# A change to a kernel

A Trainium2 kernel in raw Bass. Each change is traced through the code before it is run; then its result is given, and at the end why.

## The inputs

From the reference program:

~~~python
D_MODEL = 1024
BATCH = 1
SEQ = 512
DEPTH = 2
N_MIXERS = 2
N_SSD_LAYERS = (DEPTH + 1) // 2
N_HGRN_LAYERS = DEPTH // 2
SSD_EXPAND = 2
SSD_D_INNER = SSD_EXPAND * D_MODEL
SSD_HEAD_DIM = 64
SSD_N_HEADS = SSD_D_INNER // SSD_HEAD_DIM
SSD_N_GROUPS = 4
SSD_HEADS_PER_GROUP = SSD_N_HEADS // SSD_N_GROUPS
SSD_D_STATE = 128
SSD_CONV_WIDTH = 4
SSD_CHUNK = 128
SSD_BC_DIM = SSD_N_GROUPS * SSD_D_STATE
SSD_CONV_DIM = SSD_D_INNER + 2 * SSD_BC_DIM
SSD_IN_DIM = SSD_D_INNER + SSD_CONV_DIM + SSD_N_HEADS
HGRN_EXPAND = 128
HGRN_N_HEADS = D_MODEL // HGRN_EXPAND
HGRN_HEAD_V = D_MODEL // HGRN_N_HEADS
HGRN_CHUNK = 64
HGRN_IN_DIM = 4 * D_MODEL
D_FF = 4 * D_MODEL
PLE_DIM = 256
DEEPNORM_ALPHA = (2.0 * DEPTH) ** 0.25
DEEPNORM_BETA = (8.0 * DEPTH) ** -0.25
LN_EPS = 1e-5
RMS_EPS = 1e-5
DEPTH_2 = 1
N_MEM = 256
MIX_WIDTH = D_MODEL
MEM_HEADS = 4
MEM_WIDTH = MIX_WIDTH // 4
MEM_HEAD_DIM = MEM_WIDTH // MEM_HEADS
MAIN_WIDTH = MIX_WIDTH - MEM_WIDTH
MLA_HEADS = 12
def setup_inputs(seed=0):
    out = dict(first_inputs(seed))
    for name, value in second_inputs(seed + 1).items():
        if name != "x":
            out[name + "_2"] = value
    return out
def setup_inputs(seed=0):
    import zlib
    import numpy as np
    out = dict(_drawn_inputs(seed))
    spreads = {}
    factors = {'ssd_conv_b': 6.378,
     'ssd_d': 8.0,
     'ssd_norm_w': 8.0,
     'hgrn_norm_w': 8.0,
     'norm_g_l0_2': 8.0,
     'q_norm_g_l0_2': 8.0,
     'kv_norm_g_l0_2': 8.0,
     'mem_norm_g_l0_2': 8.0,
     'final_norm_g_2': 2.785}
    for name, (base, spread) in spreads.items():
        noise = np.random.default_rng([zlib.crc32(name.encode()), seed]).standard_normal(out[name].shape)
        drawn = base * np.exp(spread * noise) if base else spread * noise
        out[name] = __import__('jax').numpy.asarray(drawn.astype(out[name].dtype))
    for name, factor in factors.items():
        out[name] = (out[name] * factor).astype(out[name].dtype)
    return out
~~~

## The kernel

This version passes the check below. Parts that the changes do not touch are left out, as marked.

~~~python
from contextlib import ExitStack
import numpy as np
import concourse.bass as bass
from concourse import mybir
ALU = mybir.AluOpType
ACT = mybir.ActivationFunctionType
AX = mybir.AxisListType
F32 = mybir.dt.float32
I32 = mybir.dt.int32
F32R = mybir.dt.float32r
ds = bass.ds
P = 128
T = 512
NT = T // P
D = 1024
KD = D // P
HALF = 512
NHALF = D // HALF
DEPTH = 2
ALPHA = (2.0 * DEPTH) ** 0.25
LN_EPS = 1e-5
RMS_EPS = 1e-5
EPS = 1e-6
ARENA = 29920
DFF = 4 * D
KF = DFF // P
PLE = 256
KP = PLE // P
S_IN = 2 * D
S_HEADS, S_P, S_GROUPS, S_N = 32, 64, 4, 128
S_HPG = S_HEADS // S_GROUPS
# ... lines 32 to 37 left out
KS = S_IN // P
# ... lines 39 to 58 left out
B_G, B_B, B_SN, B_NG, B_MG, B_QG, B_KG, B_HG = 0, 32, 64, 80, 88, 96, 99, 101
B_ROWS = 102
# ... lines 61 to 81 left out
class Banks:
    def __init__(self):
        self.before = [0] * 8
        self.table = {}
    def stage(self, stage, uses, turns=1):
        per = [0] * 8
        for name, b in uses:
            self.table[stage, name] = (b, self.before[b] + per[b], b)
            per[b] += 1
        for name, b in uses:
            bank, first, _ = self.table[stage, name]
            self.table[stage, name] = (bank, first, per[bank])
        for b in range(8):
            self.before[b] += per[b] * turns
    def at(self, stage, name, i=0):
        bank, first, per = self.table[stage, name]
        return bank, first + i * per
def first_and_last(k, n):
    return {"start": k == 0, "stop": k == n - 1}
def build(nc, x, p, cst, par_a, par_b, w_ssd, w_dt, dt_bias, a_log, d_skip, w_ssd_out, w_hgrn, w_hgrn_out,
          ln_g, ln_b, w_mlp1, w_mlp2, w_gate, w_proj, mem, pos, w_mla, w_uq, w_ukv, w_mem, w_mla_out, fin_g, out):
    with ExitStack() as ctx:
# ... lines 104 to 111 left out
        rn = sb("rn", [P, NT, D])
        fT = sb("fT", [P, KD, T])
        fT_base = nc.sbuf_base - 4 * KD * T
# ... lines 115 to 118 left out
        col_b = sb("col_b", [P, B_ROWS])
        eps_h = sb("eps_h", [P, 1])
        pT = sb("pT", [P, DEPTH, KP, T])
# ... lines 122 to 125 left out
        arena = sb("arena", [P, ARENA])
        arena_base = nc.sbuf_base - 4 * ARENA
        psum = ctx.enter_context(nc.psum_tensor("psum", [P, 8, HALF], F32))
        tri = con[:, C_TRI:C_TRI + P]
        ones = con[:, C_ONE:C_ONE + P]
        at = [0]
        def carve(*shape):
            n = int(np.prod(shape))
            assert at[0] + n <= ARENA, (at[0], n)
            v = arena[:, at[0]:at[0] + n]
            at[0] += n
            if len(shape) == 2:
                v = v.rearrange("p (a b) -> p a b", a=shape[0])
# ... lines 139 to 160 stand in the diff
        da = carve(NT, S_HEADS)
        acs = carve(NT, S_HEADS)
        tot = carve(NT, S_HEADS)
# ... lines 164 to 188 stand in the diff
            return nc.alloc_sbuf_tensor_at(name, [P, *shape], F32R, offset=base)
        in_hi, in_lo = over("in_hi", fT_base, KD, T), over("in_lo", res_base, KD, T)
        bc_lo = over("bc_lo", gb_base, KD, 256)
# ... lines 192 to 197 stand in the diff
                return z_his[g % 2], z_lo
            first = {"bc": 2 * (g % 2), "x01": 1, "x23": 2 - 2 * (g % 2)}[unit]
# ... lines 200 to 203 left out
        w_hi, w_lo = part("w_hi", 17920, KD, HALF), part("w_lo", 22016, KD, HALF)
# ... lines 205 to 207 left out
        at[0] = 0
# ... lines 209 to 215 left out
        at[0] = 9728
# ... lines 217 to 230 left out
        at[0] = 0
# ... lines 232 to 241 left out
        at[0] = at_pre
# ... lines 243 to 250 left out
        at[0] = max(at[0], at_post)
# ... lines 252 to 266 left out
        units_begun = sem("units_begun")
        blocks_begun = sem("blocks_begun")
        high_made = sem("high_made")
        low_made = sem("low_made")
        input_high = sem("input_high")
        input_low = sem("input_low")
        bank_full = [sem(f"bank_full{b}") for b in range(8)]
        bank_free = [sem(f"bank_free{b}") for b in range(8)]
        con_in = sem("con_in")
        x_in = [sem(f"x_in{t}") for t in range(NT)]
        p_in = sem("p_in")
# ... lines 278 to 287 left out
        def sig(name):
            if name not in named:
                named[name] = sem(name)
            return named[name]
        banks = Banks()
# ... lines 293 to 307 stand in the diff
            banks.stage(stage, [(t, t) for t in range(NT)], NHALF)
        def mlp_banks(i):
            banks.stage(f"mlp{i}", [((kind, m), 4 * (u % 2) + m) for u, kind in enumerate(MLP_UNITS) for m in range(4)], QUARTERS)
            norm_banks(f"norm{i}1", 0)
# ... lines 312 to 319 stand in the diff
        banks.stage("hgrn", [(n, b) for n, b in (("q", 0), ("f", 1), ("vg0", 2), ("vg1", 3))]
# ... lines 321 to 346 left out
        out_banks("mla_out")
# ... lines 348 to 354 stand in the diff
            n_units += n
# ... lines 356 to 358 left out
        def slot_of(stage, n=0):
            return slots[(unit0[stage] + n) % 2]
        def as_k(s, cols=HALF):
            return s[:, 0:4096 // cols * cols].rearrange("p (k n) -> p k n", n=cols)
        LAND = 4 * 16
        def landed(pe, stage, n=0, i=0, per=0):
            u = unit0[stage] + n
            pe.wait_ge(units_landed[u % 2], LAND * (u // 2 + 1) + i * (LAND * (per // 2)))
        def wait_taken(eng, stage, name, i=0):
            b, n = banks.at(stage, name, i)
            eng.wait_ge(bank_free[b], n + 1)
        def wait_full(eng, stage, name, i=0):
            b, n = banks.at(stage, name, i)
            eng.wait_ge(bank_full[b], n + 1)
            return b
        def wait_filled_before(eng, stage, name, i=0):
# ... lines 375 to 377 left out
        def by_block(ap, t=NT):
            return ap.rearrange("p (t l) -> p t l", t=t)
        block = ctx.enter_context(nc.Block())
        @block.sync
        def _(sp):
            def slot_free(stage, n=0, i=0, per=0):
                u = unit0[stage] + n
# ... lines 385 to 392 stand in the diff
                    sp.sem_inc(sig("slot_given"), 1)
                elif u >= 2:
                    sp.wait_ge(units_begun, u + i * per)
                    sp.sem_inc(sig("slot_given"), 1)
                return slots[u % 2], units_landed[u % 2]
            def load(view, w, stage, n=0, i=0, per=0):
                s, done = slot_free(stage, n, i, per)
                nk = view[1]
                dst = s[:, 0:nk * view[2]].rearrange("p (k n) -> p k n", k=nk)
# ... lines 402 to 415 left out
            def load_bc(g):
                for n, c0 in enumerate((S_B, S_C)):
                    sp.dma_start(bc_w[:, :, n * P:(n + 1) * P], w3[:, :, c0 + g * S_N:c0 + (g + 1) * S_N]).then_inc(bc_in, 16)
# ... lines 419 to 423 left out
            for dst, src in ((dbias, dt_bias), (aneg, a_log), (dskip, d_skip)):
                sp.dma_start(dst, src.partition_broadcast(P)).then_inc(ssd_small_in, 16)
            sp.dma_start(s_par[0:A_ROWS, 0, :], par_a).then_inc(par_in, 16)
            sp.dma_start(s_par[0:B_ROWS, 1, :], par_b).then_inc(par_in, 16)
            load_half(0, 0, S_X)
# ... lines 429 to 436 stand in the diff
            for h in range(NHALF):
# ... lines 438 to 445 stand in the diff
            def load_mlp(i):
                def up(j, n, q):
                    load((P, KD, HALF), rows_cols(w_mlp1[i], 0, (q + j) * (2 * HALF) + n * HALF, HALF), f"mlp{i}", 4 * j + n, q, 4)
# ... lines 449 to 454 stand in the diff
                    down(1, q)
# ... lines 456 to 459 left out
            def load_ple(i):
# ... lines 461 to 463 left out
                dst = s[:, 0:KP * D].rearrange("p (k n) -> p k n", k=KP)
# ... lines 465 to 508 left out
        def _(pe):
            def claim(stage, name, i=0):
                b, n = banks.at(stage, name, i)
                if not isinstance(n, int) or n > 0:
                    pe.wait_ge(bank_free[b], n)
                return b
            def turn(b, cols, src, kp=P, mp=P):
                return pe.transpose(psum[0:mp, b, cols:cols + kp], src, con[0:kp, C_ID:C_ID + kp])
# ... lines 517 to 524 left out
            def norm_turns(stage, after):
                n = norms[0]
                norms[0] += 1
                for t in range(NT):
                    if after is not None:
                        after(t)
                    if t > 0:
                        turn_rows(stage, rn, t - 1, norm_ready, NT * n + t)
                return lambda: turn_rows(stage, rn, NT - 1, norm_ready, NT * (n + 1))
# ... lines 534 to 568 left out
            def decay_sums():
                pe.wait_ge(sig("da_ready"), 1)
                for name, left in (("acs", tri), ("tot", ones)):
                    b = claim("dt", name)
# ... lines 573 to 578 stand in the diff
                def feature_block(name, unit, hi_lo, col, waits):
# ... lines 580 to 601 left out
                def z_tile(t):
                    b = claim(stage, ("z", t))
                    tokens = slice(t * P, (t + 1) * P)
                    for k in range(KD):
# ... lines 606 to 609 left out
                        if t == 0 and k == 0:
                            m.then_inc(units_begun, 1)
# ... lines 612 to 614 left out
                    turn_dt()
# ... lines 616 to 628 stand in the diff
                    m = pe.matmul(psum[:, b, t * P:(t + 1) * P], BT[:, t * P:(t + 1) * P], CT[:, t * P:(t + 1) * P],
                                  start=True, stop=True)
                m.then_inc(bank_full[b], 1)
                b = claim(stage, "BT")
# ... lines 633 to 642 stand in the diff
                x_turn(2)
                spread_sums(6)
                z_tile(1)
                x_turn(3)
# ... lines 647 to 652 stand in the diff
                        pe.wait_ge(sig("xw_ready"), g * 4 + 4)
                    b = claim(stage, ("st", c))
                    pe.matmul(psum[:, b, :], Btok[:, c, :], xw[:, c, :], start=True, stop=True).then_inc(bank_full[b], 1)
# ... lines 656 to 672 left out
            def turn_p():
                pe.wait_ge(p_in, 16 * DEPTH)
                for i in range(DEPTH):
                    for k in range(KP):
                        b = claim("p_turn", ("p", i, k))
                        for t in range(NT):
                            m = turn(b, t * P, s_p[i][:, t, k * P:(k + 1) * P])
# ... lines 680 to 698 stand in the diff
                    landed(pe, stage, h * n_units_ + n)
                    w = as_k(slot_of(stage, h * n_units_ + n))
                    def tile(t, n=n, last=last, w=w):
                        b = t if n else claim(stage, t, h)
                        for k in range(KD):
                            m = pe.matmul(psum[:, b, :], left(n * KD + k, t), w[:, k, :],
                                          start=(n == 0 and k == 0), stop=(last and k == KD - 1))
                            if t == 0 and k == 0:
                                m.then_inc(units_begun, 1)
                        if last:
                            m.then_inc(bank_full[b], 1)
                    if last:
# ... lines 711 to 729 stand in the diff
                    if begins:
                        pe.wait_ge(low_made, first + (k + 1) + i * (per * KD))
                    if ready:
# ... lines 733 to 749 stand in the diff
                def up(n, q, cols=None, **part):
# ... lines 751 to 754 left out
                def down(h, q, **results):
                    times_parts(stage, 2 + h, lambda t, k: (hid_hi[:, k, t * P:(t + 1) * P], hid_lo[:, k, t * P:(t + 1) * P],
                                                            w_hi[:, k, :], w_lo[:, k, :]),
                                lambda t: (stage, (MLP_UNITS[2 + h], t), q), q, 4,
                                ready=None if h else lambda k: pe.wait_ge(sig("hidden_low"), (KF * i + k + 1) + q * KD), **results)
# ... lines 760 to 765 stand in the diff
# ... lines 766 to 1050 left out
        def _(act):
            def full(stage, name, i=0):
                return wait_full(act, stage, name, i)
            def turned_out(stage, t, gain=None, bias=None, name=lambda t, h: (t, h), half=0):
# ... lines 1055 to 1058 left out
                for c in range(4):
                    k = 4 * half + c
                    src, dst, g = psum[:, b, c * P:(c + 1) * P], fT[:, k, t * P:(t + 1) * P], col_b[:, gain + k:gain + k + 1]
# ... lines 1062 to 1101 left out
            act.activation(ecs, acs, ACT.Exp)
# ... lines 1103 to 1108 stand in the diff
                    act.drain()
                    b = full(stage, name)
                    act.activation(cv[:, n % 3, :], psum[:, b, :], ACT.Identity,
                                   scale=col_a[:, blk + A_CW + 3 * CONV_BLOCKS:blk + A_CW + 3 * CONV_BLOCKS + 1],
                                   bias=col_a[:, blk + A_CB:blk + A_CB + 1]).then_inc(sig("conv_begun"), 1)
# ... lines 1114 to 1116 left out
                def exp_diff(j):
# ... lines 1118 to 1124 left out
                    act.activation(Mh[:, j, :], Mh[:, j, :], ACT.Exp, scale=-1.0).then_inc(sig("exp_ready"), 1)
                def x_out(m):
                    b = full(stage, ("xt", m))
                    act.copy(xr[:, :, m * P:(m + 1) * P], by_block(psum[:, b, :])).then_inc(bank_free[b], 1)
                conv_start(0, "B", g + 16)
# ... lines 1130 to 1147 stand in the diff
                x_out(1)
# ... lines 1149 to 1157 left out
                for t in range(NT):
                    b = full(stage, ("z", t))
                    act.activation(zs[:, t, :], psum[:, b, :], ACT.Silu).then_inc(bank_free[b], 1)
# ... lines 1161 to 1185 stand in the diff
                u = part0[stage] + n
                for k in range(KD):
                    if follows:
                        act.wait_ge(blocks_begun, (u - 1) * KD + (k + 2) + i * (per * KD))
                    act.copy(w_hi[:, k, :], as_k(slot_of(stage, n))[:, k, :]).then_inc(high_made, 1)
# ... lines 1191 to 1195 left out
            def norm(stage=None, gain=None, bias=None, parts=False, meanwhile=None, before_last=None):
# ... lines 1197 to 1240 left out
            def ple(i):
                split_high(f"gate{i}", 1)
                for h in range(NHALF):
# ... lines 1244 to 1250 stand in the diff
                cols = slice(c * P, (c + 1 + (c == 2)) * P)
                act.copy(w_hi[:, :, cols], as_k(slot_of("hgrn", par))[:, :, cols]).then_inc(sig("cols_high"), 1)
# ... lines 1253 to 1278 left out
            def ends(par, h):
# ... lines 1280 to 1431 left out
        def _(dve):
            def full(stage, name, i=0):
                return wait_full(dve, stage, name, i)
# ... lines 1435 to 1457 left out
            def ssd_low(g, unit):
                hi, lo = ssd_parts(g, unit)
                raw = {"bc": bc_w, "x01": as_k(slots[0])[:, :, 0:256], "x23": as_k(slots[0])[:, :, 256:512],
                       "z": as_k(slots[1])}[unit]
                step = 1 if unit == "z" else 2
                for n in range(KD // step):
                    ks = slice(step * n, step * n + step)
                    dve.wait_ge(sig("ssd_high"), ssd_split(g, unit, n))
                    dve.tensor_tensor(lo[:, ks, :], raw[:, ks, :], hi[:, ks, :].bitcast(F32),
                                      ALU.subtract).then_inc(sig("ssd_low"), 1)
# ... lines 1468 to 1492 left out
            dve.tensor_tensor(decay_end, tot, acs, ALU.subtract).then_inc(sig("sums_ready"), 1)
            ssd_low(0, "x01")
# ... lines 1495 to 1500 stand in the diff
                    dve.wait_ge(sig("conv_begun"), g * 6 + (n + 1))
# ... lines 1502 to 1513 left out
                def x_dt(m):
                    wait_taken(dve, stage, ("xt", m))
                    dst = xdt[:, :, m * P:(m + 1) * P].rearrange("p t (h d) -> p t h d", h=2)
                    src = xr[:, :, m * P:(m + 1) * P].rearrange("p t (h d) -> p t h d", h=2)
                    h = g * S_HPG + 2 * m
                    dve.tensor_tensor(dst, src, dt_all[:, :, h:h + 2].unsqueeze(3)
                                      .broadcast_to([P, NT, 2, S_P]), ALU.mult).then_inc(sig("xdt_ready"), 1)
# ... lines 1521 to 1537 stand in the diff
                    ssd_low(g + 1, "bc")
# ... lines 1539 to 1545 left out
                for c in range(NT - 1):
# ... lines 1547 to 1551 left out
                    if c:
                        dve.tensor_tensor(prev[:, c, :], prev[:, c, :], psum[:, b, :], ALU.add).then_inc(bank_free[b], 1)
# ... lines 1554 to 1559 stand in the diff
                        dve.drain()
                    b = full(stage, ("yd", c))
                    dve.tensor_tensor(ybuf, psum[:, b, :], xr[:, c, :], ALU.add).then_inc(bank_free[b], 1)
                    if c:
# ... lines 1564 to 1567 left out
                        dve.drain()
# ... lines 1569 to 1603 stand in the diff
                    dve.bn_stats(st6[:, t, h, :], src[:, h * HALF:(h + 1) * HALF])
# ... lines 1605 to 1611 left out
            def norm(t, src, dst, eps, centred, gain=None):
# ... lines 1613 to 1623 left out
            def split_low(stage, n=0, i=0, per=0):
                first = (part0[stage] + n) * KD
                for k in range(KD):
                    dve.wait_ge(high_made, first + (k + 1) + i * (per * KD))
                    dve.tensor_tensor(w_lo[:, k, :], as_k(slot_of(stage, n))[:, k, :], w_hi[:, k, :].bitcast(F32),
                                      ALU.subtract).then_inc(low_made, 1)
# ... lines 1630 to 1634 left out
            def add_and_norm(add, meanwhile=None, before_last=None):
# ... lines 1636 to 1648 left out
                input_parts(NT - 1)
# ... lines 1650 to 1656 stand in the diff
                    dve.scalar_tensor_tensor(rn[:, t, cols], res[:, t, cols], ALPHA, psum[:, b, :], ALU.mult, ALU.add)\
                        .then_inc(bank_free[b], 1)
                for t in range(NT):
# ... lines 1660 to 1665 stand in the diff
                def hidden(n, q):
                    def low(c):
                        dve.wait_ge(sig("hidden_high"), (KF * i + 4 * n + c + 1) + q * KD)
                        dve.tensor_tensor(hid_lo[:, 4 * n + c, :], sq[:, c % 3, :], hid_hi[:, 4 * n + c, :].bitcast(F32),
                                          ALU.subtract).then_inc(sig("hidden_low"), 1)
# ... lines 1671 to 1678 left out
                def add(t, h, q):
# ... lines 1680 to 1702 left out
                add_and_norm(lambda t: add(t, 1, q),
                             before_last=lambda: split_low(f"gate{i}"))
            def ple(i):
                split_low(f"gate{i}", 1)
                dve.wait_ge(res_ready, NT * (2 * i + 2))
                for t in range(NT):
                    for h in range(NHALF):
                        cols = slice(h * HALF, (h + 1) * HALF)
                        b = full(f"proj{i}", (h, t))
                        wait_taken(dve, f"gate{i}", (h, t))
# ... lines 1713 to 1719 stand in the diff
                dve.wait_ge(sig("cols_high"), h * 3 + (c + 1))
                cols = slice(c * P, (c + 1 + (c == 2)) * P)
                dve.tensor_tensor(w_lo[:, :, cols], as_k(slot_of("hgrn", par))[:, :, cols], w_hi[:, :, cols].bitcast(F32),
                                  ALU.subtract).then_inc(sig("cols_low"), 1)
# ... lines 1724 to 1743 left out
            def from_middle(par, h, n):
                half = 64 >> n
# ... lines 1746 to 2102 left out
~~~

## The check

Each version is built for the chip and then run in the instruction-level simulator with its race detector on. The run must end, and the outputs must be finite and agree with the reference within bounds. A version can fail by a data race, a semaphore race, a deadlock, NaN or inf, wrong values, a read of memory that it has not written, or a refusal by the build. The simulator fills memory that was never written with NaN and refuses most reads of bytes that still belong to an earlier tile. The race detector takes semaphore waits and drains, with what follows from them, as order. Queue order serves between TensorE's matmuls and transposes, except in the row-tile case below; on another engine it does not order a compute instruction's write after an earlier compute instruction's read, whatever the distance. It also counts as data races, when nothing orders them, two engines on one PSUM bank and 32-partition quadrant, reads included; two matmuls from different row tiles of one tiling mode into one bank and quadrant; and two Pool instructions in which different Q7 cores both read or both write the same 16 partitions, the cores being counted from each operand's start partition. A wait on an engine's compute instruction covers its earlier compute instructions. Most reads of SBUF or PSUM bytes last written under another tensor's name are refused, padding included.

## Change 1, to the kernel above

~~~diff
--- before.py
+++ after.py
@@ -139,22 +139,24 @@
             if len(shape) == 3:
                 v = v.rearrange("p (a b c) -> p a b c", a=shape[0], b=shape[1])
             return v
-        s_par = carve(2, P)
-        at[0] = 0
+        xdt = carve(NT, HALF)
+        xw = carve(NT, HALF)
+        xr = carve(NT, HALF)
+        zs = carve(NT, HALF)
+        prev = carve(NT - 1, HALF)
+        yT_b = carve(KD, T)
+        yT_a = carve(KD, T)
+        assert at[0] == 17920
+        ring_first = at[0]
+        at[0] += 3 * KD * 256
+        cv = carve(3, T)
         BT = carve(T)
+        assert at[0] == 26112
         CT = carve(T)
         Btok = carve(NT, P)
         CBm = carve(NT, P)
-        cv = carve(3, T)
-        xr = carve(NT, HALF)
-        xdt = carve(NT, HALF)
-        xw = carve(NT, HALF)
-        Mh = carve(S_HPG, T)
-        zs = carve(NT, HALF)
-        prev = carve(NT - 1, HALF)
         ybuf = carve(HALF)
         yoff = carve(HALF)
-        y_hi = carve(2, S_IN)
         small = carve(5, S_HEADS)
         dbias, aneg, dskip, dtmp, _ = [small[:, n, :] for n in range(5)]
         dt_all = carve(NT, S_HEADS)
@@ -164,25 +166,18 @@
         decay_end = carve(NT, S_HEADS)
         ecs = carve(NT, S_HEADS)
         edec = carve(NT, S_HEADS)
+        ssq = carve(S_GROUPS, NT)
+        srs = carve(2, S_GROUPS, NT)
         sp1, sp2 = [zs[:, 1, n * P:(n + 1) * P].rearrange("p (t h) -> p t h", t=NT) for n in range(2)]
-        ssq = carve(NT, S_GROUPS)
-        srs = carve(2, NT * S_GROUPS)
-        ring_first = at[0]
-        at[0] += 3 * KD * 256
-        assert at[0] <= ARENA, at[0]
         wdt = xw[:].rearrange("p t d -> p (t d)")[:, 0:KD * P].rearrange("p (k n) -> p k n", k=KD)
-        xw_first, xdt_first = 3584 + 2 * 2048, 3584 + 2048
+        xdt_first, xw_first = 0, 2048
         dtT = zs[:, 0, :]
-        s_p = [arena[:, ring_first + i * NT * PLE:ring_first + (i + 1) * NT * PLE].rearrange("p (t n) -> p t n", t=NT)
+        s_par = prev[:, 0, 0:2 * P].rearrange("p (a n) -> p a n", a=2)
+        s_p = [arena[:, 26112 + i * NT * PLE:26112 + (i + 1) * NT * PLE].rearrange("p (t n) -> p t n", t=NT)
                for i in range(DEPTH)]
-        y_lo = rn[:].rearrange("p t d -> p (t d)").rearrange("p (t d) -> p t d", t=2)
-        ys = [y_lo[:, 0, :], y_lo[:, 1, :], y_hi[:, 0, :], y_hi[:, 1, :]]
+        Mh = rn[:].rearrange("p t d -> p (t d)").rearrange("p (j l) -> p j l", j=S_HPG)
         bc_w = gb[:].rearrange("p a b -> p (a b)").rearrange("p (k n) -> p k n", k=KD)
         x_rows = rn
-        yT = [Mh[:].rearrange("p a b -> p (a b)")[:, 0:KS * P].rearrange("p (k l) -> p k l", k=KS),
-              Mh[:].rearrange("p a b -> p (a b)")[:, KS * P:2 * KS * P].rearrange("p (k l) -> p k l", k=KS),
-              arena[:, 0:2048].rearrange("p (k l) -> p k l", k=KS),
-              arena[:, 3584:3584 + 2048].rearrange("p (k l) -> p k l", k=KS)]
         def part(name, first, *shape):
             return nc.alloc_sbuf_tensor_at(name, [P, *shape], F32R, offset=arena_base + 4 * first)
         def over(name, base, *shape):
@@ -192,6 +187,8 @@
         x_lo, z_lo = over("x_lo", slots_base, KD, HALF), over("z_lo", slots_base + 4 * 4096, KD, HALF)
         rings = [part(f"ring{n}", ring_first + n * KD * 256, KD, 256) for n in range(3)]
         z_his = [part(f"z_hi{n}", ring_first + n * KD * 256, KD, HALF) for n in range(2)]
+        yT_hi = [over("yT_hi_a", fT_base, KD, T), part("yT_hi_b", 0, KD, T)]
+        yT_lo = [part("yT_lo_a", 13824, KD, T), part("yT_lo_b", 9728, KD, T)]
         wdt_hi, wdt_lo = part("wdt_hi", xdt_first, KD, P), part("wdt_lo", xw_first, KD, P)
         def ssd_parts(g, unit):
             if unit == "z":
@@ -293,15 +290,14 @@
         banks.stage("start", [("par", 0), ("par_b", 1)] + [(("x", t, h), 2 + (2 * t + h) % 4) for t in range(NT) for h in range(2)])
         banks.stage("dt", [("dt", 4), ("dtt", 5), ("acs", 6), ("tot", 7)])
         for g in range(S_GROUPS):
-            banks.stage(f"ssd{g}", [("B", 0), ("C", 1), (("acs", 0), 4), (("acs", 1), 5), (("x", 0), 2), (("acs", 2), 6),
-                                    (("acs", 3), 7), (("x", 1), 3), ("CB", 4), ("BT", 5), (("x", 2), 0), (("xt", 0), 6),
-                                    (("acs", 4), 7), (("x", 3), 1), (("xt", 1), 4), (("acs", 5), 5), (("z", 0), 2),
-                                    (("xt", 2), 6), (("acs", 6), 7), (("z", 1), 3), (("xt", 3), 4), (("acs", 7), 5),
-                                    (("z", 2), 0), (("z", 3), 1), (("st", 0), 6), (("st", 1), 7), (("st", 2), 4),
-                                    (("yd", 0), 5), (("yd", 1), 6), (("yo", 1), 7), (("yd", 2), 2), (("yo", 2), 4),
-                                    (("yd", 3), 3), (("yo", 3), 5)])
-        banks.stage("p_turn", [(("p", i, k), 2 * i + k) for i in range(DEPTH) for k in range(KP)])
-        banks.stage("yT", [((t, g), 4 + g) for t in range(NT) for g in range(S_GROUPS)])
+            last = g == S_GROUPS - 1
+            banks.stage(f"ssd{g}", [("B", 0), ("C", 1)] + [(("yt", c), 4 + c) for c in range(NT) if g]
+                        + [(("x", 0), 2), (("acs", 0), 4), (("acs", 1), 5), (("x", 1), 3), (("acs", 2), 6), (("acs", 3), 7),
+                           (("x", 2), 0), ("CB", 4), ("BT", 5), (("xt", 0), 6), (("x", 3), 1), (("acs", 4), 7),
+                           (("xt", 1), 4), (("acs", 5), 5), (("z", 0), 2), (("xt", 2), 6), (("acs", 6), 7), (("z", 1), 3),
+                           (("xt", 3), 4), (("acs", 7), 5), (("z", 2), 0), (("z", 3), 1), (("st", 0), 6), (("st", 1), 7),
+                           (("st", 2), 4), (("yd", 0), 5), (("yd", 1), 6), (("yo", 1), 7), (("yd", 2), 2), (("yo", 2), 4),
+                           (("yd", 3), 3), (("yo", 3), 0 if last else 1)])
         def norm_banks(stage, first=4):
             banks.stage(stage, [((t, h), first + (2 * t + h) % 4) for t in range(NT) for h in range(2)])
         def out_banks(stage):
@@ -312,8 +308,10 @@
         def ple_banks(i):
             banks.stage(f"gate{i}", [((h, t), (4, 0)[h] + t) for h in range(NHALF) for t in range(NT)])
             banks.stage(f"proj{i}", [((h, t), (4, 0)[h] + t) for t in range(NT) for h in range(NHALF)])
-        out_banks("ssd_out")
+        banks.stage("ssd_out", [((0, t), b) for t, b in enumerate((1, 5, 6, 7))] + [(("yt", c), (4, 2, 3, 4)[c]) for c in range(NT)]
+                    + [((1, t), b) for t, b in enumerate((0, 2, 3, 1))])
         norm_banks("norm00")
+        banks.stage("p_turn", [(("p", i, k), 4 + 2 * i + k) for i in range(DEPTH) for k in range(KP)])
         mlp_banks(0)
         ple_banks(0)
         norm_banks("turn0")
@@ -348,7 +346,7 @@
         order = [("ssd", 2 * S_GROUPS), ("ssd_out", 4), ("mlp0", 4 * QUARTERS), ("gate0", 2), ("proj0", 1), ("hgrn", H_HEADS),
                  ("hgrn_out", 2), ("mlp1", 4 * QUARTERS), ("gate1", 2), ("proj1", 1), ("mem", 1), ("cq", 1), ("ckv", 1), ("qm", 1),
                  ("mgate", 2), ("uq", 1), ("ukv", 1), ("mla_out", 2)]
-        in_parts = ("mlp0", "gate0", "hgrn_out", "mlp1", "gate1")
+        in_parts = ("ssd_out", "mlp0", "gate0", "hgrn_out", "mlp1", "gate1")
         unit0, part0, split_units, n_units = {}, {}, [], 0
         for name, n in order:
             unit0[name] = n_units
@@ -385,8 +383,6 @@
                 if stage in in_parts and u - 2 in split_units:
                     sp.wait_ge(low_made, (split_units.index(u - 2) + 1) * KD + i * (per * KD))
                     sp.sem_inc(sig("slot_given"), 1)
-                elif stage == "mlp0" and n == 1:
-                    wait_full(sp, "ssd_out", NT - 1, NHALF - 1)
                 elif stage == "hgrn_out" or stage == "hgrn" and per:
                     head = n if stage == "hgrn" else H_HEADS + n
                     sp.wait_ge(sig("cols_low"), 3 * (head - 1) + i * (3 * per))
@@ -429,8 +425,9 @@
             load_half(0, 1, S_Z)
             sp.dma_start(con[:, C_MASK:], cst[:, C_MASK:]).then_inc(sig("masks_in"), 16)
             for g in range(1, S_GROUPS):
+                sp.wait_ge(units_begun, 2 * g - 1)
+                load_bc(g)
                 sp.wait_ge(units_begun, 2 * g)
-                load_bc(g)
                 load_half(g, 0, S_X)
                 sp.wait_ge(units_begun, 2 * g + 1)
                 load_half(g, 1, S_Z)
@@ -438,8 +435,6 @@
                 for n in range(2):
                     load((P, KD, HALF), rows_cols(w_ssd_out, n * D, h * HALF, HALF), "ssd_out", 2 * h + n)
                     if h == n == 0:
-                        for i in range(DEPTH):
-                            sp.dma_start(s_p[i], p[i].rearrange("(t p) n -> p t n", p=P)).then_inc(p_in, 16)
                         sp.wait_ge(sig("inputs_used"), 1)
                         for t in range(NT):
                             sp.dma_start(res[:, t, :], x[t * P:(t + 1) * P, :]).then_inc(x_in[t], 16)
@@ -449,6 +444,9 @@
                 def down(h, q):
                     load((P, KD, HALF), rows_cols(w_mlp2[i], q * D, h * HALF, HALF), f"mlp{i}", 2 + h, q, 4)
                 up(0, 0, 0)
+                if i == 0:
+                    for j in range(DEPTH):
+                        sp.dma_start(s_p[j], p[j].rearrange("(t p) n -> p t n", p=P)).then_inc(p_in, 16)
                 up(0, 1, 0)
                 with sp.Fori(0, QUARTERS - 1) as q:
                     down(0, q)
@@ -573,6 +571,13 @@
                     for t in range(NT):
                         m = pe.matmul(psum[:, b, t * S_HEADS:(t + 1) * S_HEADS], left, da[:, t, :], start=True, stop=True)
                     m.then_inc(bank_full[b], 1)
+            def y_turn(stage, g):
+                for c in range(NT):
+                    pe.wait_ge(sig("y_normed"), g * NT + c + 1)
+                    b = claim(stage, ("yt", c))
+                    for k in range(4):
+                        m = turn(b, k * P, xr[:, c, k * P:(k + 1) * P])
+                    m.then_inc(bank_full[b], 1)
             def ssd_group(g):
                 stage = f"ssd{g}"
                 bc_part, x01, x23, z_part = [ssd_parts(g, unit) for unit in ("bc", "x01", "x23", "z")]
@@ -616,13 +621,17 @@
                 feature_block("C", "bc", bc_part, P, False)
                 if g == 0:
                     decay_sums()
+                else:
+                    y_turn(stage, g - 1)
+                feature_block(("x", 0), "x01", x01, 0, True)
+                if g == 0:
                     pe.wait_ge(sig("sums_ready"), 1)
                 spread_sums(0)
                 spread_sums(1)
-                feature_block(("x", 0), "x01", x01, 0, True)
+                feature_block(("x", 1), "x01", x01, P, False)
                 spread_sums(2)
                 spread_sums(3)
-                feature_block(("x", 1), "x01", x01, P, False)
+                feature_block(("x", 2), "x23", x23, 0, True)
                 pe.wait_ge(sig("conv_silu"), g * 6 + 2)
                 b = claim(stage, "CB")
                 for t in range(NT):
@@ -633,10 +642,9 @@
                 for t in range(NT):
                     m = turn(b, t * P, BT[:, t * P:(t + 1) * P])
                 m.then_inc(bank_full[b], 1)
-                feature_block(("x", 2), "x23", x23, 0, True)
                 x_turn(0)
+                feature_block(("x", 3), "x23", x23, P, False)
                 spread_sums(4)
-                feature_block(("x", 3), "x23", x23, P, False)
                 x_turn(1)
                 spread_sums(5)
                 z_tile(0)
@@ -647,6 +655,9 @@
                 spread_sums(7)
                 z_tile(2)
                 z_tile(3)
+                if g == S_GROUPS - 1:
+                    wait_taken(pe, stage, ("z", NT - 1))
+                    pe.sem_inc(sig("inputs_used"), 1)
                 wait_taken(pe, stage, "BT")
                 for c in range(NT - 1):
                     if c == 0:
@@ -680,19 +691,6 @@
                         m.then_inc(bank_full[b], 1)
             for g in range(S_GROUPS):
                 ssd_group(g)
-            wait_taken(pe, f"ssd{S_GROUPS - 1}", ("z", NT - 1))
-            pe.sem_inc(sig("inputs_used"), 1)
-            turn_p()
-            for t in range(NT):
-                pe.wait_ge(sig("y_normed"), t + 1)
-                for g in range(S_GROUPS):
-                    b = claim("yT", (t, g))
-                    for c in range(4):
-                        m = turn(b, c * P, ys[t][:, (4 * g + c) * P:(4 * g + c + 1) * P])
-                    m.then_inc(bank_full[b], 1)
-            for t in range(NT):
-                for g in range(S_GROUPS):
-                    wait_taken(pe, "yT", (t, g))
             def times_out(stage, left, n_units_, h, static=False):
                 for n in range(n_units_):
                     last = n == n_units_ - 1
@@ -711,19 +709,13 @@
                         return tile
                     for t in range(NT):
                         tile(t)
-            def out_and_norm(stage, norm, left, n_units_):
-                tile = times_out(stage, left, n_units_, 0)
-                for t in range(NT):
-                    tile(t)
-                return norm_turns(norm, times_out(stage, left, n_units_, 1))
-            last_turn = out_and_norm("ssd_out", "norm00", lambda k, t: yT[t][:, k, :], 2)
             inputs_split = [0]
             def next_input():
                 before = NT * inputs_split[0]
                 inputs_split[0] += 1
                 return lambda n: pe.wait_ge(input_low, before + n)
             def times_parts(stage, n, operands, use, i=0, per=0, cs=range(4), begins=True, ends=True, ready=None,
-                            cols=None):
+                            cols=None, opens=True, closes=True):
                 first = (part0[stage] + n) * KD
                 bank = {}
                 for k in range(KD):
@@ -733,17 +725,29 @@
                         ready(k)
                     for c in cs:
                         if k == 0:
-                            bank[c] = claim(*use(c)) if cols is None or begins else banks.at(*use(c))[0]
+                            bank[c] = claim(*use(c)) if opens and (cols is None or begins) else banks.at(*use(c))[0]
                         still_hi, still_lo, moving_hi, moving_lo = operands(c, k)
                         for n_pass, (a, m_) in enumerate(((still_hi, moving_hi), (still_hi, moving_lo), (still_lo, moving_hi))):
-                            m = pe.matmul(psum[:, bank[c], cols or slice(0, HALF)], a, m_, start=k == 0 and n_pass == 0,
-                                          stop=k == KD - 1 and n_pass == 2)
+                            m = pe.matmul(psum[:, bank[c], cols or slice(0, HALF)], a, m_, start=opens and k == 0 and n_pass == 0,
+                                          stop=closes and k == KD - 1 and n_pass == 2)
                             if c == cs[0] and n_pass == 0 and (begins if k == 0 else ends):
                                 m.then_inc(blocks_begun, 1)
                             if c == cs[0] and n_pass == 1 and k == 0 and begins:
                                 m.then_inc(units_begun, 1)
-                        if k == KD - 1 and (cols is None or ends):
+                        if closes and k == KD - 1 and (cols is None or ends):
                             m.then_inc(bank_full[bank[c]], 1)
+            def ssd_out(n, **results):
+                h, part_ = n // 2, n % 2
+                times_parts("ssd_out", n, lambda t, k: (yT_hi[part_][:, k, t * P:(t + 1) * P], yT_lo[part_][:, k, t * P:(t + 1) * P],
+                                                        w_hi[:, k, :], w_lo[:, k, :]),
+                            lambda t: ("ssd_out", (h, t)), opens=part_ == 0, closes=part_ == 1,
+                            ready=None if h else lambda k: pe.wait_ge(sig("yT_low"), part_ * KD + k + 1), **results)
+            for t in range(NT):
+                ssd_out(0, cs=(t,), begins=t == 0, ends=t == NT - 1)
+            y_turn("ssd_out", S_GROUPS - 1)
+            ssd_out(1)
+            ssd_out(2)
+            last_turn = norm_turns("norm00", lambda t: ssd_out(3, cs=(t,), begins=t == 0, ends=t == NT - 1))
             def mlp(i, last_turn):
                 stage = f"mlp{i}"
                 input_ready = next_input()
@@ -760,6 +764,8 @@
                 input_ready(2)
                 up(0, 0, slice(0, T // 2), ends=False)
                 last_turn()
+                if i == 0:
+                    turn_p()
                 input_ready(NT)
                 up(0, 0, slice(T // 2, T), begins=False)
                 with pe.Fori(0, QUARTERS - 1) as q:
@@ -1103,6 +1109,17 @@
             act.activation(edec, tot, ACT.Exp).then_inc(sig("decays"), 1)
             wait_taken(act, "start", "par")
             wait_taken(act, "start", "par_b")
+            def y_out(stage, g, c):
+                b = full(stage, ("yt", c))
+                dst = (yT_a, yT_b)[g // 2][:, 4 * (g % 2):4 * (g % 2) + 4, c * P:(c + 1) * P]
+                act.copy(dst, by_block(psum[:, b, :])).then_inc(bank_free[b], 1)
+            def out_high(n, k):
+                if k == 0:
+                    landed(act, "ssd_out", n)
+                if n:
+                    act.wait_ge(blocks_begun, (n - 1) * KD + (k + 2))
+                row = B_SN + (n % 2) * KD + k
+                act.mul(w_hi[:, k, :], as_k(slot_of("ssd_out", n))[:, k, :], col_b[:, row:row + 1]).then_inc(high_made, 1)
             def ssd_group(g):
                 stage = f"ssd{g}"
                 def conv_start(n, name, blk):
@@ -1130,18 +1147,21 @@
                 conv_start(1, "C", g + 20)
                 silu(0, "B", BT)
                 silu(1, "C", CT)
+                if g:
+                    for c in (0, 2):
+                        y_out(stage, g - 1, c)
+                conv_start(2, ("x", 0), 4 * g)
                 exp_diff(0)
                 exp_diff(1)
-                conv_start(2, ("x", 0), 4 * g)
+                conv_start(3, ("x", 1), 4 * g + 1)
                 exp_diff(2)
                 exp_diff(3)
-                conv_start(3, ("x", 1), 4 * g + 1)
                 silu(2, ("x", 0), cv[:, 2, :])
                 silu(3, ("x", 1), cv[:, 0, :])
                 ssd_high(g, "z")
+                conv_start(4, ("x", 2), 4 * g + 2)
                 b = full(stage, "BT")
                 act.copy(Btok, by_block(psum[:, b, :])).then_inc(bank_free[b], 1)
-                conv_start(4, ("x", 2), 4 * g + 2)
                 x_out(0)
                 silu(4, ("x", 2), cv[:, 1, :])
                 conv_start(5, ("x", 3), 4 * g + 3)
@@ -1161,25 +1181,30 @@
                 if g + 1 < S_GROUPS:
                     ssd_high(g + 1, "x01")
                     ssd_high(g + 1, "x23")
+                else:
+                    for k in range(KD):
+                        out_high(0, k)
+                        act.copy(yT_hi[0][:, k, :], yT_a[:, k, :]).then_inc(sig("yT_high"), 1)
                 for c in range(NT):
                     act.wait_ge(sig("y_gated"), g * NT + (c + 1))
-                    act.activation(zs[:, c, :], ys[c][:, g * HALF:(g + 1) * HALF], ACT.Square,
-                                   accum_out=ssq[:, c, g:g + 1]).then_inc(sig("ssq_ready"), 1)
+                    act.activation(zs[:, c, :], xr[:, c, :], ACT.Square, accum_out=ssq[:, g, c:c + 1]).then_inc(sig("ssq_ready"), 1)
+                act.wait_ge(sig("sms_ready"), g + 1)
+                act.activation(srs[:, 1, g, :], srs[:, 0, g, :], ACT.Sqrt).then_inc(sig("srs_ready"), 1)
             for g in range(S_GROUPS):
                 ssd_group(g)
-            act.wait_ge(sig("sms_ready"), 1)
-            act.activation(srs[:, 1, :], srs[:, 0, :], ACT.Sqrt).then_inc(sig("srs_ready"), 1)
-            for i in range(DEPTH):
-                for k in range(KP):
-                    b = full("p_turn", ("p", i, k))
-                    act.copy(pT[:, i, k, :], psum[:, b, :]).then_inc(bank_free[b], 1)
-            for t in range(NT):
-                for g in (0, 2):
-                    b = full("yT", (t, g))
-                    for c in range(4):
-                        k = 4 * g + c
-                        m = act.mul(yT[t][:, k, :], psum[:, b, c * P:(c + 1) * P], col_b[:, B_SN + k:B_SN + k + 1])
-                    m.then_inc(bank_free[b], 1)
+            full(f"ssd{S_GROUPS - 1}", ("yd", NT - 1))
+            for k in range(4):
+                act.copy(yT_hi[1][:, k, :], yT_b[:, k, :]).then_inc(sig("yT_high"), 1)
+            def y_out_high(c):
+                b = full("ssd_out", ("yt", c))
+                act.copy(yT_hi[1][:, 4:8, c * P:(c + 1) * P], by_block(psum[:, b, :])).then_inc(sig("yT_high"), 1)
+            for k in range(KD):
+                out_high(1, k)
+            for c in range(NT):
+                y_out_high(c)
+            for n in (2, 3):
+                for k in range(KD):
+                    out_high(n, k)
             norms = [0]
             def split_high(stage, n=0, i=0, per=0, follows=True):
                 landed(act, stage, n, i, per)
@@ -1244,7 +1269,11 @@
                     for t in range(NT):
                         b = full(f"gate{i}", (h, t))
                         act.activation(sg[:, t, h * HALF:(h + 1) * HALF], psum[:, b, :], ACT.Sigmoid).then_inc(bank_free[b], 1)
-            norm("norm00", B_G, B_B, parts=True, meanwhile=lambda: split_high("mlp0", follows=False))
+            norm("norm00", B_G, B_B, parts=True, before_last=lambda: split_high("mlp0"))
+            for i in range(DEPTH):
+                for k in range(KP):
+                    b = full("p_turn", ("p", i, k))
+                    act.copy(pT[:, i, k, :], psum[:, b, :]).then_inc(bank_free[b], 1)
             mlp(0)
             ple(0)
             def split_cols_high(par, c):
@@ -1495,6 +1524,19 @@
             ssd_low(0, "x23")
             def by_head(ap, nh):
                 return ap.rearrange("p (h d) -> p h d", h=nh)
+            def y_out(stage, g, c):
+                b = full(stage, ("yt", c))
+                dst = (yT_a, yT_b)[g // 2][:, 4 * (g % 2):4 * (g % 2) + 4, c * P:(c + 1) * P]
+                dve.tensor_copy(dst, by_block(psum[:, b, :])).then_inc(bank_free[b], 1)
+            def out_low(n, k):
+                row = B_SN + (n % 2) * KD + k
+                dve.wait_ge(high_made, n * KD + k + 1)
+                dve.scalar_tensor_tensor(w_lo[:, k, :], as_k(slot_of("ssd_out", n))[:, k, :], col_b[:, row:row + 1],
+                                         w_hi[:, k, :].bitcast(F32), ALU.mult, ALU.subtract).then_inc(low_made, 1)
+            def yT_parts(half, k):
+                dve.wait_ge(sig("yT_high"), half * KD + k + 1)
+                dve.tensor_tensor(yT_lo[half][:, k, :], (yT_a, yT_b)[half][:, k, :], yT_hi[half][:, k, :].bitcast(F32),
+                                  ALU.subtract).then_inc(sig("yT_low"), 1)
             def ssd_group(g):
                 stage = f"ssd{g}"
                 def taps(n, name, blk):
@@ -1521,17 +1563,20 @@
                 heads = slice(g * S_HPG, (g + 1) * S_HPG)
                 taps(0, "B", g + 16)
                 taps(1, "C", g + 20)
+                if g:
+                    for c in (1, 3):
+                        y_out(stage, g - 1, c)
                 taps(2, ("x", 0), 4 * g)
                 taps(3, ("x", 1), 4 * g + 1)
+                ssd_low(g, "z")
+                taps(4, ("x", 2), 4 * g + 2)
                 b = full(stage, "CB")
                 dve.tensor_tensor(CBm, by_block(psum[:, b, :]), tri.unsqueeze(1).broadcast_to([P, NT, P]), ALU.mult)\
                     .then_inc(bank_free[b], 1)
                 dve.drain()
+                x_dt(0)
                 for j in range(4):
                     weights(j)
-                ssd_low(g, "z")
-                taps(4, ("x", 2), 4 * g + 2)
-                x_dt(0)
                 taps(5, ("x", 3), 4 * g + 3)
                 x_dt(1)
                 if g + 1 < S_GROUPS:
@@ -1554,6 +1599,10 @@
                     else:
                         dve.tensor_copy(prev[:, c, :], psum[:, b, :]).then_inc(bank_free[b], 1)
                     dve.drain()
+                if g == S_GROUPS - 1:
+                    for k in range(KD):
+                        out_low(0, k)
+                        yT_parts(0, k)
                 dve.wait_ge(sig("xD_ready"), g * 4 + 4)
                 for c in range(NT):
                     if c:
@@ -1569,35 +1618,33 @@
                         dve.tensor_tensor(ybuf, ybuf, yoff, ALU.add)
                     dve.drain()
                     wait_taken(dve, stage, ("z", c))
-                    dve.tensor_tensor(ys[c][:, g * HALF:(g + 1) * HALF], ybuf, zs[:, c, :], ALU.mult).then_inc(sig("y_gated"), 1)
+                    dve.tensor_tensor(xr[:, c, :], ybuf, zs[:, c, :], ALU.mult).then_inc(sig("y_gated"), 1)
+                dve.wait_ge(sig("ssq_ready"), NT * (g + 1))
+                dve.tensor_scalar(srs[:, 0, g, :], ssq[:, g, :], 1.0 / HALF, RMS_EPS, ALU.mult, ALU.add).then_inc(sig("sms_ready"), 1)
                 if g + 1 < S_GROUPS:
                     ssd_low(g + 1, "x01")
+                dve.wait_ge(sig("srs_ready"), g + 1)
+                dve.reciprocal(srs[:, 0, g, :], srs[:, 1, g, :])
+                dve.drain()
+                for c in range(NT):
+                    dve.tensor_scalar(xr[:, c, :], xr[:, c, :], srs[:, 0, g, c:c + 1], None, ALU.mult).then_inc(sig("y_normed"), 1)
+                if g + 1 < S_GROUPS:
                     ssd_low(g + 1, "x23")
             for g in range(S_GROUPS):
                 ssd_group(g)
-            dve.wait_ge(sig("ssq_ready"), NT * S_GROUPS)
-            dve.tensor_scalar(srs[:, 0, :], ssq[:].rearrange("p t g -> p (t g)"), 1.0 / HALF, RMS_EPS, ALU.mult, ALU.add)\
-                .then_inc(sig("sms_ready"), 1)
-            dve.wait_ge(sig("srs_ready"), 1)
-            dve.reciprocal(srs[:, 0, :], srs[:, 1, :])
+            for k in range(4):
+                yT_parts(1, k)
+            for k in range(KD):
+                out_low(1, k)
+            for c in range(NT):
+                b = banks.at("ssd_out", ("yt", c))[0]
+                dve.wait_ge(sig("yT_high"), KD + 4 + c + 1)
+                m = dve.tensor_tensor(yT_lo[1][:, 4:8, c * P:(c + 1) * P], by_block(psum[:, b, :]),
+                                      yT_hi[1][:, 4:8, c * P:(c + 1) * P].bitcast(F32), ALU.subtract).then_inc(bank_free[b], 1)
             dve.drain()
-            def y_turned(t):
-                for g in (1, 3):
-                    b = full("yT", (t, g))
-                    for c in range(4):
-                        k = 4 * g + c
-                        m = dve.tensor_scalar(yT[t][:, k, :], psum[:, b, c * P:(c + 1) * P], col_b[:, B_SN + k:B_SN + k + 1],
-                                              None, ALU.mult)
-                    m.then_inc(bank_free[b], 1)
-            for t in range(NT):
-                for g in range(S_GROUPS):
-                    n = t * S_GROUPS + g
-                    m = dve.tensor_scalar(ys[t][:, g * HALF:(g + 1) * HALF], ys[t][:, g * HALF:(g + 1) * HALF],
-                                          srs[:, 0, n:n + 1], None, ALU.mult)
-                m.then_inc(sig("y_normed"), 1)
-                if t:
-                    y_turned(t - 1)
-            y_turned(NT - 1)
+            dve.sem_inc(sig("yT_low"), 4)
+            for k in range(KD):
+                out_low(2, k)
             norms = [0]
             def stats(src, t, eps, centred):
                 for h in range(2):
@@ -1650,7 +1697,7 @@
                 norms[0] += 1
                 inputs_split[0] += 1
             def mixer_and_norm(out_stage, meanwhile=None, name=lambda h, t: (t, h),
-                               before_last=None):
+                               before_last=None, between=None):
                 def add(t, h=1):
                     b = full(out_stage, *name(h, t))
                     cols = slice(h * HALF, (h + 1) * HALF)
@@ -1660,6 +1707,8 @@
                     if out_stage == "ssd_out":
                         dve.wait_ge(x_in[t], 32)
                     add(t, 0)
+                if between:
+                    between()
                 add_and_norm(add, meanwhile, before_last)
             def mlp(i):
                 stage = f"mlp{i}"
@@ -1713,7 +1762,11 @@
                         dve.tensor_tensor(sg[:, t, cols], sg[:, t, cols], psum[:, b, :], ALU.mult).then_inc(bank_free[b], 1)
                     dve.drain()
                     dve.tensor_tensor(res[:, t, :], res[:, t, :], sg[:, t, :], ALU.add).then_inc(sig(f"ple_done{i}"), 1)
-            mixer_and_norm("ssd_out", lambda: split_low("mlp0"))
+            def last_out_low():
+                for k in range(KD):
+                    out_low(3, k)
+            mixer_and_norm("ssd_out", name=lambda h, t: ((h, t), 0), between=last_out_low,
+                           before_last=lambda: split_low("mlp0"))
             mlp(0)
             ple(0)
             def split_cols_low(par, h, c):
~~~

### Trace

1. The hunks in order.
- Arena carving: `xdt, xw, xr, zs, prev` first, then `yT_b`, `yT_a`, ring, `cv`, `BT`, `CT`, `Btok`, `CBm`, `ybuf`, `yoff`, small arrays; `ssq` and `srs` reshaped.
- Views: `s_par` into `prev`, `s_p` at 26112, `Mh` over `rn`, new `yT_hi` and `yT_lo`.
- Bank plan: `("yt", c)` in ssd stages and in "ssd_out"; "p_turn" after "norm00"; "yT" gone.
- `in_parts` gains "ssd_out"; the mlp0 slot wait is removed.
- SP: `load_bc(g)` waits `2 * g - 1`; `s_p` loads move after `up(0, 0, 0)`.
- PE: `y_turn`, reordered blocks, `inputs_used` moved, `times_parts` gains `opens`/`closes`, `ssd_out` by parts.
- ACT: `y_out`, `out_high`, `y_out_high`, per-group sqrt.
- DVE: `y_out`, `out_low`, `yT_parts`, per-group norm, `last_out_low`.

2. Space in words. 4 × 2048 = 8192; `prev` 1536 gives 9728; `yT_b` 13824; `yT_a` 17920; ring 24064; `cv` 25600; `BT` 26112, as asserted. `CT`, `Btok`, `CBm`, `ybuf` and `yoff` reach 28672, `small` 28832, seven 128-word arrays 29728, `ssq` 29744, `srs` 29776. ARENA is 29920, so 144 words (576 bytes) remain. `s_p` spans 26112 to 28160, which ends exactly at the end of `ybuf`. It fits.

3. Does the earlier `load_bc(g)` overwrite `bc_w`/`bc_lo` while PE still reads them? The x unit of group g−1 brings `units_begun` to 2(g−1)+1 = 2g−1, and PE issues the B and C blocks before `("x", 0)`. A wait on that matmul covers the earlier ones, whose split inputs ACT and DVE had already made. Closed.

4. Does `xr[:, c, :]` survive as the holder of the gated y? The yd add reads it, `dve.drain()` follows, then the gate writes it. ACT squares it after `y_gated`, and DVE scales it after `ssq_ready` and `srs_ready`. PE turns it after `y_normed`. The next group's `x_out` waits for ("xt", 0), which PE issues after `y_turn`. Closed.

5. Can `out_high(0, k)` overwrite the ring while the z operands are in use? `w_hi` covers 17920 to 22016, and `z_hi1` covers 19968 to 24064. ACT has by then waited `full(stage, ("z", t))` for all four t, so PE has finished with them. `out_low(0, k)` reaches `cv` and `BT`, and waits on `high_made`, which follows that. Closed.

6. Is the ssd bank plan in PE order? For g = 1: B 0, C 1, yt 4 to 7, x0 2, acs0 and acs1 at 4 and 5, x1 3, acs2 and acs3 at 6 and 7, x2 0, CB 4, BT 5, xt0 6, x3 1. The printed PE calls come in that order. yo3 is at bank 1, or bank 0 in the last group, which leaves bank 1 for `("ssd_out", (0, 0))` after z3. It matches.

7. How many `blocks_begun` increments does unit 0 give? The loop is `ssd_out(0, cs=(t,), begins=t == 0, ends=t == NT - 1)`, and the condition is `(begins if k == 0 else ends)`. At t = 0 only k = 0 increments: 1. At t = 1 and t = 2 none do. At t = 3, k = 1..7 increment: 7 more. The total is 8. ssd_out is the first name in `in_parts`, so `part0` starts at 0 and the count before it is 0, in agreement with `(u - 1) * KD + (k + 2)` in `split_high`.

8. ACT after the last group: four `yT_high` copies, then `for k in range(KD): out_high(1, k)`, then `for c in range(NT): y_out_high(c)`. `out_high(1, k)` waits `blocks_begun >= (1 - 1) * 8 + k + 2`. For k = 0 that is 2, for k = 6 it is 8, both met by unit 0. For k = 7 it is 9. The ninth increment is the first matmul of `ssd_out(1)`, since that call has `begins` true.

9. What stands before `ssd_out(1)` on PE? `y_turn("ssd_out", S_GROUPS - 1)`. Its banks are `(4, 2, 3, 4)[c]`. For c = 0 the claim of bank 4 needs yo2 freed, and DVE does that. c = 1 and c = 2 take banks 2 and 3, freed after yd2 and yd3. For c = 3 the bank is 4 again: `per[4]` is 1 at that point, so the claim waits `bank_free[4]` for one more than c = 0 did, that is, for yt0 to be freed.

10. Who frees yt0? ACT's `y_out_high` increments only `yT_high`. The sole release is in DVE's loop over the four `c`, `.then_inc(bank_free[b], 1)`, after `dve.wait_ge(sig("yT_high"), KD + 4 + c + 1)`. For c = 0 that is 13: 8 from `yT_a`, 4 from `yT_b`, and the first `y_out_high`. ACT issues that one only after `out_high(1, 7)`. DVE itself stands behind `out_low(1, 7)`, which waits `high_made >= 1 * 8 + 8 = 16`, the increment of that same `out_high(1, 7)`.

11. Can another increment break this? `blocks_begun` is raised in `times_parts`; the next call of it in PE's program is `ssd_out(1)`, behind the blocked claim. The Trainium skill's architecture page says that each engine has its own instruction stream and program counter and that engines synchronize only through semaphores, so PE does not skip past its wait. The ring is: PE at the yt3 claim waits for DVE, DVE at `out_low(1, 7)` waits for ACT, and ACT at `out_high(1, 7)` waits for PE's `ssd_out(1)`. No SP load enters it, because unit 1's slot waits `units_begun` 9, met at t = 0 of unit 0.

12. Remaining places. `mixer_and_norm` gets `((h, t), 0)`, which unpacks to the right key and index. `opens`/`closes` start each accumulation in part 0 and stop it in part 1, with no other group begun in banks 1, 5, 6, 7 between. `yT_low` reaches 8 + 4 + 4 = 16. The `s_p` load follows `low_made` for unit 2, after the last `ybuf` use. These hold, though the later ones would not be reached.

13. Weighing: the ring of waits in steps 8 to 11 depends on no timing. Counts 8 against 9, and the second use of bank 4, decide it on every schedule. No race was found in the printed lines before that point. The forecast is a hang in the ssd output projection, with PE, ACT and DVE waiting on each other.

Verdict before the run: it deadlocks (chance of passing: 4 in 100).

### Result

The version deadlocked.

~~~text
DeadlockException: Deadlock detected!
simulate(): machine quiescent with 31 timeline(s) still parked — deadlock:
  core 0 I-11910: parked on SemWait { wait: SyncWait { sync_type: semaphore, id: 104, ant_name: Some("high_made"), wait_mode: sem_ge_imm, wait_value: Some(16), wait_reg: None }, receive_overhead_ns: 7 }
  core 0 I-14566: parked on SemWait { wait: SyncWait { sync_type: semaphore, id: 134, ant_name: Some("norm_ready"), wait_mode: sem_ge_imm, wait_value: Some(1), wait_reg: None }, receive_overhead_ns: 35 }
[cut]
~~~

## Trying a fix

Steps 8 to 11 found it: the parked `high_made` wait of 16 is DVE's `out_low(1, 7)`; the other printed line waits on `norm_ready`, further on, and the list is cut. The repair tried here turns `("yt", 3)` without reusing bank 4; bank 0 is idle after `("yo", 3)`.

~~~diff
--- before.py
+++ after.py
@@ -309,5 +309,5 @@
             banks.stage(f"gate{i}", [((h, t), (4, 0)[h] + t) for h in range(NHALF) for t in range(NT)])
             banks.stage(f"proj{i}", [((h, t), (4, 0)[h] + t) for t in range(NT) for h in range(NHALF)])
-        banks.stage("ssd_out", [((0, t), b) for t, b in enumerate((1, 5, 6, 7))] + [(("yt", c), (4, 2, 3, 4)[c]) for c in range(NT)]
+        banks.stage("ssd_out", [((0, t), b) for t, b in enumerate((1, 5, 6, 7))] + [(("yt", c), (4, 2, 3, 0)[c]) for c in range(NT)]
                     + [((1, t), b) for t, b in enumerate((0, 2, 3, 1))])
         norm_banks("norm00")
~~~

All four turns now claim banks released before them, so `ssd_out(1)` starts and gives the ninth `blocks_begun`; ACT, then DVE, move on and release bank 0 before `(1, 0)` needs it. Bank 1 for `(1, 3)` waits on `add(0, 0)`, which needs only the first matmul of `ssd_out(2)`. `Banks` recounts the later uses. The risk left is a race or a count in the norm and mlp0 code, partly left out, which the hang hid. Chance of passing: 77 in 100.

The patched version passed the check.

The run confirms that separating the fourth turn from bank 4 ends the hang and that the rest passes; the patched version was not run on a chip. This cures the fault and keeps the change whole; `(1, 0)` now also waits for the release of `("yt", 3)`. "needs only" is too narrow: `add(0, 0)` also needs bank 1 full and `x_in[0]` at 32. Running `y_turn` after block 0 of `ssd_out(1)` should also end the hang, by the printed counts; that form was not run.

## Why change 1 failed

The deciding rule is that each engine's stream stops at an unmet wait, which step 11 infers from the Trainium skill's architecture page (each engine has its own instruction stream and program counter). Before the change, `ssd_out` was not in `in_parts`, so no copy of its weights waited on `blocks_begun`, and the "yT" banks were released by ACT and DVE with no split in front. The skill's hang page lists unsatisfiable waits, so a chip would likely hang too (not run).

The trace in hindsight. The forecast was right. Steps 7 to 11 decided it, and the printed `high_made` value confirms the wait named in step 10. Step 3 rests on left-out lines of `feature_block` for the place of the increment, and step 7 on left-out lines that fill `part0`. The first result left the later accesses of step 12 untested, since that run stopped before them; the patched version ran them and passed. The engine of the parked `norm_ready` wait is not printed, and that wait is likely a consequence.

To carry over. When a change makes one engine split the next unit's blocks ahead into a single buffer, check whether the last block's wait needs that next unit to begin, and whether the beginning depends on work queued behind that block, such as the release of a PSUM bank used twice.
